# Hybrid layer: chunked gated recurrence in parallel with latent attention

A Trainium2 kernel in Tile, and a series of changes to it. Each change is traced through the code, then its result is given.

The layer runs a list of small operations, `PROGRAM`, which holds the recurrence over two halves of 512 tokens, and then attention and the output projection. `stage_a` normalises and transposes the input into a high part `uH` and a low part `uL`, and `proj` multiplies both by weights that `load_w` splits the same way. For each of four head-pair blocks `prep` and `units` build the chunk matrices, `inverse` and `finish` invert the triangular ones, and `chain` carries the state over eight chunks of 64 tokens. PSUM is shared through the tags `pj` with four slots and `wk` and `ch` with two each, while SBUF tags are reused by many tiles. The scheduler derives the semaphores from tile accesses, and `issue_after` with `BEHIND` adds edges from earlier operations to later ones.

## The inputs

The reference program's inputs, by name, type and shape:

~~~text
x: float32 [1, 1024, 1024]
positions: int32 [1, 1024]
norm_pre_g: float32 [1, 1024]
w_in: float32 [1, 1024, 3136]
mla_q_norm_g: float32 [1, 256]
mla_w_uq: float32 [1, 256, 768]
mla_kv_norm_g: float32 [1, 128]
mla_w_ukv: float32 [1, 128, 1024]
rw_mu: float32 [1, 1664]
rw_w0: float32 [1, 512]
rw_w2: float32 [1, 64, 512]
rw_a0: float32 [1, 512]
rw_a2: float32 [1, 64, 512]
rw_k_k: float32 [1, 512]
rw_k_a: float32 [1, 512]
rw_r_k: float32 [1, 8, 64]
rw_ln_g: float32 [1, 512]
rw_ln_b: float32 [1, 512]
w_out: float32 [1, 1024, 1024]
norm_post_g: float32 [1, 1024]
~~~

## The kernel

This version passes the check below. Parts that the changes do not touch are left out, as marked.

~~~python
import contextlib
import math
import concourse.bass as bass
import concourse.tile as tile
from concourse import mybir
F32 = mybir.dt.float32
F32R = mybir.dt.float32r
BF16 = mybir.dt.bfloat16
I32 = mybir.dt.int32
AF = mybir.ActivationFunctionType
ALU = mybir.AluOpType
AX = mybir.AxisListType
PSUM = bass.MemoryType.PSUM
DRAM = bass.MemoryType.DRAM
T = 1024
D = 1024
HALF = 512
CH = 64
NCH = HALF // CH
CO_R, CO_K, CO_V, CO_X, CO_Z = 448, 960, 1472, 1984, 2112
EPS = 1e-6
GN_EPS = 64e-5
LAM = math.exp(-0.5)
SCALE = 192 ** -0.5
V_MU_R, V_MU_K, V_MU_V, V_MU_X = 0, 4, 8, 12
V_W0, V_A0, V_KK, V_KA, V_RK, V_LG, V_LB = 13, 17, 21, 25, 29, 33, 37
V_PRE, V_QG, V_KVG = 41, 49, 51
NV = 52
C_ID, C_MA, C_CA, C_BO, C_CE, C_IF = 0, 128, 256, 384, 512, 640
NC_ = 672
TWO_PI_PARTS = (6.28125, 0.001934051513671875, 1.2552365660667419e-06, 1.5893254712295857e-08)
def hymba_layer(tc, *args):
    with tc.block(name="layer", schedule_with_timeline_sim=True):
        layer(tc, *args)
def layer(tc, x, pos, w_in, w_out, w_uq, w_ukv, vecs, w2, a2, consts, post_g, out):
    nc = tc.nc
    V, S, G, PE, SP = nc.vector, nc.scalar, nc.gpsimd, nc.tensor, nc.sync
    uid = [0]
    def alloc(pool, shape, tag, dt=F32, bufs=None):
        uid[0] += 1
        kw = {} if bufs is None else {"bufs": bufs}
        return pool.tile(list(shape), dt, tag=tag, name=f"{tag}_{uid[0]}", **kw)
    def rstd(ss, scale):
        G.tensor_scalar(ss, ss, scale, EPS, ALU.mult, ALU.add)
        return G.tensor_tensor(ss, ss, mhalf[:, 0:ss.shape[-1]], ALU.pow)
    def bc(ap, shape):
        return ap.to_broadcast(list(shape))
    with tc.tile_pool(name="sb", bufs=1) as cp, \
            tc.tile_pool(name="psum", bufs=2, space=PSUM) as PP, \
            tc.tile_pool(name="dr", bufs=1, space=DRAM) as dp:
        def pj(shape=(128, 512)):
            return alloc(PP, shape, "pj", bufs=4)
        def wk(shape=(128, 512)):
            return alloc(PP, shape, "wk", bufs=2)
        def chp(shape=(128, 512)):
            return alloc(PP, shape, "ch", bufs=2)
        cst = alloc(cp, (128, NC_), "cst")
        vec = alloc(cp, (128, NV), "vec")
        def load_x(t):
            xh = [alloc(cp, (128, 512), tag) for tag in (("v", "sq"), ("sg", "cs"), ("a", "k"), ("kf", "r"))[t % 4]]
            for i in range(2):
                SP.dma_start(xh[i], x[t * 128:(t + 1) * 128, i * 512:(i + 1) * 512])
            return xh
# ... lines 64 to 68 left out
        causal = cst[:, C_CA:C_CA + 128]
        bones = cst[:, C_BO:C_BO + 128]
        center = cst[:, C_CE:C_CE + 128]
        invf = cst[:, C_IF:C_IF + 32]
# ... lines 73 to 103 left out
        E = locals()
# ... lines 105 to 107 left out
        for op in " ".join(PROGRAM).split():
            name = op.rstrip("0123456789")
            with contextlib.ExitStack() as stack:
                for first in BEHIND.get(op, "").split():
                    for ins in done[first]:
                        stack.enter_context(tc.issue_after(ins.ins))
                done[op] = ops[name](*(int(i) for i in op[len(name):]))
PROGRAM = (
    "A0 X0 Z00 P00 E00 B Z01 P01 E01 Z02 P02 E02 P03 E03 I0 M0 Z03 Z04 Z05 Y06 A1 F0 C0 N00 G00 N01 G01 T0 X1",
    "P10 Z10 E10 Z11 P11 E11 Z12 P12 E12 P13 E13 I1 F1 C1 N10 G10 N11 G11 M1 Z13 T1 W Z14 Z15 Z16 Z17 U K J Q0",
    "Q1 Q2 Q3 S",
)
BEHIND = {"X0": "A0", "F0": "A1", "Z11": "C0", "K": "F1", "S": "U", "B": "E00"}
def recurrence(tc, E):
    nc = tc.nc
    V, S, G, PE, SP = nc.vector, nc.scalar, nc.gpsimd, nc.tensor, nc.sync
    alloc, bc = E["alloc"], E["bc"]
    vec, omm, oka, hka, nkk, hwa, hln, plast, Sst = (
        E[k] for k in ("vec", "omm", "oka", "hka", "nkk", "hwa", "hln", "plast", "Sst"))
    ident, maskA, bones, center, scmask, id2 = (E[k] for k in ("ident", "maskA", "bones", "center", "scmask", "id2"))
    epst, x, w_in, w2, a2 = (E[k] for k in ("epst", "x", "w_in", "w2", "a2"))
    zs, yrw, cTd, krd, bvd = (E[k] for k in ("zs", "yrw", "cTd", "krd", "bvd"))
    P1, pj, wk, chp = E["cp"], E["pj"], E["wk"], E["chp"]
    def col(c):
        return vec[:, c:c + 1]
    ev = (slice(0, 64), slice(64, 128))
    le = [(l, e) for l in range(2) for e in range(2)]
    uH = alloc(P1, (128, 8, HALF), "uH", F32R)
    uL = alloc(P1, (128, 8, HALF), "uL", F32R)
    def stage_a(h):
        first = None
        for pr in range(2):
            xs = []
            for q in range(2):
                t = h * 4 + pr * 2 + q
                xh = E["xs"].pop(t, None) or E["load_x"](t)
                ss = alloc(P1, (128, 2), "ss1", bufs=4)
                for i in range(2):
# ... lines 146 to 149 left out
                for i in range(2):
                    if h:
                        S.activation(xh[i], xh[i], AF.Copy, scale=ss[:, 0:1])
                    else:
                        V.tensor_scalar(xh[i], xh[i], ss[:, 0:1], 1.0, ALU.mult, ALU.mult)
                xs.append(xh)
            for k2 in range(4):
                ps = pj((128, 2, 256))
                for kk in range(2):
                    kb = k2 * 2 + kk
                    for q in range(2):
                        turned = PE.transpose(ps[:, kk, q * 128:(q + 1) * 128], xs[q][kb // 4][:, (kb % 4) * 128:(kb % 4 + 1) * 128], ident)
                for kk in range(2):
                    kb = k2 * 2 + kk
                    sl = slice(pr * 256, pr * 256 + 256)
                    S.activation(uH[:, kb, sl], ps[:, kk], AF.Copy, scale=col(V_PRE + kb))
                    V.scalar_tensor_tensor(uL[:, kb, sl], ps[:, kk], col(V_PRE + kb),
                                           uH[:, kb, sl].bitcast(F32), ALU.mult, ALU.subtract)
            first = first or turned
        return norm, first
    keys = [None]
    def load_w(src, shape):
        wf = alloc(P1, shape, "wf", bufs=3)
        SP.dma_start(wf, src)
        w_ = alloc(P1, (shape[0], 2) + shape[1:], "w", F32R, bufs=2)
        wh, wl = w_[:, 0], w_[:, 1]
        S.copy(wh, wf)
        n = shape[1]
        for i in range(0, n, max(1, n // 4)):
            sl = slice(i, i + max(1, n // 4))
            if shape[2] > 256:
                for j in range(0, shape[2], 224):
                    js = slice(j, j + 224)
                    G.tensor_tensor(wl[:, sl, js], wf[:, sl, js], wh[:, sl, js].bitcast(F32), ALU.subtract)
            else:
                G.tensor_tensor(wl[:, sl], wf[:, sl], wh[:, sl].bitcast(F32), ALU.subtract)
        return wh, wl
    def proj(c0):
        wh, wl = load_w(w_in[:, c0:c0 + 128].rearrange("(k p) n -> p k n", p=128), (128, 8, 128))
        ps = pj()
        n = 0
        for kb in range(8):
            for w_, u_ in ((wh, uH), (wh, uL), (wl, uH)):
                keys[0] = PE.matmul(ps, w_[:, kb], u_[:, kb], start=(n == 0), stop=(n == 23))
                n += 1
        return ps
    def shifted(ps, vi, tag, bufs):
        o = alloc(P1, (128, 512), tag, bufs=bufs)
        S.activation(o, ps, AF.Copy, scale=omm[:, vi:vi + 1])
        V.scalar_tensor_tensor(o[:, 1:512], ps[:, 0:511], col(vi), o[:, 1:512], ALU.mult, ALU.add)
        S.activation(o[:, 0:1], plast[:, vi:vi + 1], AF.Identity, bias=o[:, 0:1], scale=col(vi))
        S.copy(plast[:, vi:vi + 1], ps[:, 511:512])
        return o
    def lora_load():
        lorat = alloc(P1, (128, 4, 512), "lora", F32R)
        lora.update(w=(lorat[:, 0], lorat[:, 1]), a=(lorat[:, 2], lorat[:, 3]))
        for nm, src in (("w", w2), ("a", a2)):
            wf = alloc(P1, (128, 512), "wf", bufs=3)
            SP.dma_start(wf[0:64], src)
            SP.dma_start(wf[64:128], src)
            wh, wl = lora[nm]
            G.tensor_scalar(wh, wf, 1.0, 1.0, ALU.mult, ALU.mult)
            G.tensor_tensor(wl, wf, wh.bitcast(F32), ALU.subtract)
    def lora_in(h):
        px = shifted(proj(CO_X), V_MU_X, "v", 1)
        th = alloc(P1, (128, 512), "sq")
        S.activation(th[0:64], px[0:64], AF.Tanh)
        xw = alloc(P1, (128, 512), "xw", F32R)
        xa = alloc(P1, (128, 512), "xa", F32R)
        V.tensor_copy(xw[0:64], th[0:64])
        V.tensor_tensor(xw[64:128], th[0:64], xw[0:64].bitcast(F32), ALU.subtract)
        V.tensor_copy(xa[64:128], px[64:128])
        V.tensor_tensor(xa[0:64], px[64:128], xa[64:128].bitcast(F32), ALU.subtract)
        xx[h] = xw, xa
    def lora_mm(nm, xx, cb):
        wh, wl = lora[nm]
        ps = pj()
        PE.matmul(ps, wh[:, cb * 128:(cb + 1) * 128], xx, start=True, stop=False)
        PE.matmul(ps, wl[:, cb * 128:(cb + 1) * 128], xx, start=False, stop=True)
        return ps
    def half_tiles(h):
        AB = alloc(P1, (128, 2, 2, NCH, 128), "AB")
        gs = [dict(
            LS=alloc(P1, (128, 2, NCH, 2, 128), "LS", bufs=2),
            BK=alloc(P1, (128, 2, NCH, 2, 64), "BK", bufs=2),
            AB=AB[:, :, g],
            SV=alloc(P1, (128, NCH, 2, 2, 64), "SV", bufs=2),
        ) for g in range(2)]
        return dict(
            g=gs, AB=AB,
            Dg=alloc(P1, (128, 4, NCH), "Dg", bufs=2),
            sa=alloc(E["dp"], (2, 2, 2, 2, NCH, 32, 32), f"sa{h}"),
        )
    def prep(h, xx, cb, gt):
        LS, Dg = gt["g"][cb // 2]["LS"][:, cb % 2], gt["Dg"][:, cb]
        xw, xa = xx
        pk = proj(CO_K + cb * 128) if (h, cb) == (0, 0) else None
        if pk is not None:
            stack = tc.issue_after(keys[0].ins)
        else:
            stack = contextlib.nullcontext()
        with stack:
            pw = lora_mm("w", xw, cb)
        sg = alloc(P1, (128, NCH, 65), "sg")
        G.memset(sg[:, :, 0:1], 0.0)
        S.activation(sg[:, :, 1:65], pw.rearrange("p (c t) -> p c t", t=64), AF.Tanh, bias=hwa[:, cb:cb + 1], scale=0.5)
        G.tensor_scalar(sg[:, :, 1:65], sg[:, :, 1:65], 0.5, 0.5, ALU.mult, ALU.add)
        pa = lora_mm("a", xa, cb)
        a = alloc(P1, (128, 512), "a")
        S.activation(a, pa, AF.Tanh, bias=hwa[:, 4 + cb:5 + cb], scale=0.5)
        cs = alloc(P1, (128, NCH, 65), "cs")
        V.tensor_tensor_scan(cs.rearrange("p c t -> p (c t)"), scmask, sg.rearrange("p c t -> p (c t)"),
                             0.0, ALU.mult, ALU.add)
        Ed = sg
        S.activation(Ed, cs, AF.Exp, scale=-LAM)
        Ei = cs[:, :, 1:65]
        S.activation(Ei, Ei, AF.Exp, scale=LAM)
        V.tensor_copy(Dg, Ed[:, :, 64])
        k = shifted(proj(CO_K + cb * 128) if pk is None else pk, V_MU_K + cb, "k", 1)
        sq = alloc(P1, (128, 512), "sq")
        S.activation(sq, k, AF.Square, scale=col(V_KK + cb))
        kf = alloc(P1, (128, 512), "kf")
        G.tensor_scalar(kf, a, hka[:, cb:cb + 1], oka[:, cb:cb + 1], ALU.mult, ALU.add)
        V.tensor_tensor(kf, k, kf, ALU.mult)
        aE = a
        V.scalar_tensor_tensor(aE.rearrange("p (c t) -> p c t", t=64), a.rearrange("p (c t) -> p c t", t=64), 1.0, Ei,
                               ALU.add, ALU.mult)
        pl = alloc(P1, (128, NCH, 3, 64), "pl")
        k3 = k.rearrange("p (c t) -> p c t", t=64)
        V.scalar_tensor_tensor(pl[:, :, 1], k3, nkk[:, cb:cb + 1], aE.rearrange("p (c t) -> p c t", t=64),
                               ALU.mult, ALU.mult)
        kf3 = kf.rearrange("p (c t) -> p c t", t=64)
        V.tensor_tensor(pl[0:64, :, 2], kf3[0:64], Ei[0:64], ALU.mult)
        V.tensor_tensor(pl[64:128, :, 0], kf3[64:128], Ei[64:128], ALU.mult)
        for e in range(2):
            r = slice(e * 64, e * 64 + 64)
            V.scalar_tensor_tensor(LS[r, :, e, 0:64], k3[r], vec[r, V_KK + cb:V_KK + cb + 1], Ed[r, :, 0:64],
                                   ALU.mult, ALU.mult)
        rr = shifted(proj(CO_R + cb * 128), V_MU_R + cb, "r", 1)
        r3 = rr.rearrange("p (c t) -> p c t", t=64)
        for e in range(2):
            r = slice(e * 64, e * 64 + 64)
            V.tensor_tensor(LS[r, :, e, 64:128], r3[r], Ed[r, :, 1:65], ALU.mult)
        rk = alloc(P1, (128, 512), "q")
        V.scalar_tensor_tensor(rk, rr, col(V_RK + cb), kf, ALU.mult, ALU.mult)
        pss = wk((128, 4, 2))
        for w_ in range(4):
            PE.matmul(pss[:, w_], sq[:, w_ * 128:(w_ + 1) * 128], bones[:, 0::64], start=True, stop=True)
        rt = alloc(P1, (128, 4, 2), "rt", bufs=2)
        V.tensor_scalar_max(rt, pss, 1e-24)
        V.reciprocal(rt, rt)
        rn = alloc(P1, (128, NCH), "rn", bufs=2)
        for e in range(2):
            for i in range(2):
                S.copy(rn[e * 64:e * 64 + 64, i::2], rt[i * 64:i * 64 + 64, :, e])
        rs = alloc(P1, (128, NCH, 2), "rs", bufs=2)
        G.memset(rs, 1.0)
        G.tensor_copy(rs[0:64, :, 0], rn[0:64])
        G.tensor_copy(rs[64:128, :, 1], rn[64:128])
        mks = []
        for c4 in range(0, NCH, 4):
            mk = alloc(P1, (128, 4, 128), "st", bufs=2)
            for ci in range(4):
                S.activation(mk[:, ci], maskA, AF.Copy, scale=rn[:, c4 + ci:c4 + ci + 1])
            mks.append(mk)
        v = shifted(proj(CO_V + cb * 128), V_MU_V + cb, "v", 1)
        return dict(rs=rs, mks=mks, rk=rk, v=v, pl=pl)
    def units(h, cb, gt, made):
        l = cb % 2
        LS, BK, AB = (gt["g"][cb // 2][k][:, l] for k in ("LS", "BK", "AB"))
        SV, Dg = gt["g"][cb // 2]["SV"][:, :, :, l], gt["Dg"][:, cb]
        rs, mks, rk, v, pl = (made[k] for k in ("rs", "mks", "rk", "v", "pl"))
        for c4 in range(0, NCH, 4):
            mk = mks[c4 // 4]
            pE = [wk((128, 4, 128)) for _ in range(2)]
            with tc.manual_schedule(engines={PE.engine}):
                for ci in range(4):
                    for e in range(2):
                        PE.matmul(pE[e][:, ci], pl[ev[e], c4 + ci, 1 - e:3 - e].rearrange("p a b -> p (a b)"),
                                  LS[ev[e], c4 + ci, e, :], start=True, stop=True)
            for e in range(2):
                r, o = slice(e * 64, e * 64 + 64), slice(64 - e * 64, 128 - e * 64)
                V.tensor_tensor(AB[r, c4:c4 + 4], pE[e][r], mk[r], ALU.mult)
                V.tensor_tensor(LS[o, c4:c4 + 4, e, :], pE[e][o],
                                bc(maskA[o].unsqueeze(1), (64, 4, 128)), ALU.mult)
        dD = alloc(P1, (128, NCH, 64), "r")
        G.tensor_tensor(dD, bc(id2.unsqueeze(1), (128, NCH, 64)), bc(Dg.unsqueeze(2), (128, NCH, 64)), ALU.mult)
        pB = [wk((128, NCH, 64)) for _ in range(2)]
        with tc.manual_schedule(engines={PE.engine}):
            for c in range(NCH):
                for e in range(2):
                    turned = PE.matmul(pB[e][:, c], pl[ev[e], c, 1 - e:3 - e].rearrange("p a b -> p (a b)"), dD[ev[e], c],
                                       start=True, stop=True)
        for e in range(2):
            V.tensor_tensor(BK[:, :, e], pB[e], bc(rs[:, :, e:e + 1], (128, NCH, 64)), ALU.mult)
        for e in range(2):
            for b in range(2):
                p0 = e * 64 + b * 32
                SP.dma_start(gt["sa"][e, b, l, cb // 2].rearrange("c j t -> j c t"),
                             AB[p0:p0 + 32, :, b * 32:b * 32 + 32])
        pb = pj()
        PE.matmul(pb, bones, rk, start=True, stop=True)
        bv = alloc(P1, (128, 512), "st", bufs=2)
        end = V.tensor_tensor(bv, pb, v, ALU.mult)
        SP.dma_start(bvd[h, cb], bv)
        pv = chp((128, 4, 128))
        for w_ in range(4):
            PE.matmul(pv[:, w_], v[:, w_ * 128:(w_ + 1) * 128], center, start=True, stop=True)
        S.copy(SV[64:128, 0::2, 0, :], pv[0:64, :, 0:64])
        V.tensor_copy(SV[64:128, 1::2, 0, :], pv[64:128, :, 0:64])
        S.copy(SV[0:64, 0::2, 1, :], pv[0:64, :, 64:128])
        V.tensor_copy(SV[0:64, 1::2, 1, :], pv[64:128, :, 64:128])
        return (end,)
    def inverse(h, gt):
        sa = gt["sa"]
        sx = alloc(E["dp"], (2, 2, 2, 2, NCH, 32, 32), f"sx{h}")
        st = alloc(E["dp"], (2, 2, 2, 2, NCH, 32, 32), f"st{h}")
        rows = "e b l g c i j -> (e b l g c) i j"
        XA = alloc(P1, (128, 2, 1024), "XA")
        X = XA[:, 0].rearrange("p (i c) -> p i c", c=32)
        At = XA[:, 1].rearrange("p (i c) -> p i c", c=32)
        SP.dma_start(At, sa.rearrange(rows))
        G.memset(XA[:, 0], 0.0)
        G.memset(XA[:, 0, 0::33], 1.0)
        for j in range(31):
            n, w = 31 - j, j + 1
            tmp = alloc(P1, (128, 256), "tmp")
            t3 = tmp[:, 0:n * w].rearrange("p (n w) -> p n w", w=w)
            V.tensor_tensor(t3, bc(At[:, j, j + 1:32].unsqueeze(2), (128, n, w)),
                            bc(X[:, j, 0:w].unsqueeze(1), (128, n, w)), ALU.mult)
            V.tensor_tensor(X[:, j + 1:32, 0:w], X[:, j + 1:32, 0:w], t3, ALU.add)
        V.tensor_copy(At, X.rearrange("p i c -> p c i"))
        SP.dma_start(sx.rearrange(rows), X)
        SP.dma_start(st.rearrange(rows), At)
        FX = alloc(P1, (128, 2048), "XA")
        X1 = FX[:, 0:1024].rearrange("p (l g c j) -> p l g c j", l=2, g=2, j=32)
        X2T, F = (FX[:, o:o + 512].rearrange("p (g c j) -> p g c j", g=2, j=32) for o in (1024, 1536))
        for e in range(2):
            SP.dma_start(X1[e * 64:e * 64 + 32].rearrange("p l g c j -> p (l g c) j"),
                         sx[e, 0].rearrange("l g c i j -> i (l g c) j"))
        for e, l in ((0, 0), (1, 0), (0, 1), (1, 1)):
            q = (e * 2 + l) * 32
            SP.dma_start(X2T[q:q + 32].rearrange("p g c j -> p (g c) j"), st[e, 1, l].rearrange("g c i j -> i (g c) j"))
        for b in range(2):
            for e in range(2):
                p0 = e * 64 + b * 32
                SP.dma_start(gt["AB"][p0:p0 + 32, :, :, :, b * 32:b * 32 + 32].rearrange("p l g c j -> p (l g c) j"),
                             st[e, b].rearrange("l g c i j -> i (l g c) j"))
        gt["XF"] = X1, X2T, F
    def finish(h, gt):
        X1, X2T, F = gt["XF"]
        for g in range(2):
            AB = gt["g"][g]["AB"]
            pF = chp((128, NCH, 32))
            for c in range(NCH):
                for l, e in le:
                    q = (e * 2 + l) * 32
                    r = slice(e * 64, e * 64 + 32)
                    PE.matmul(pF[q:q + 32, c], AB[r, l, c, 32:64], X1[r, l, g, c], start=True, stop=True)
            V.tensor_copy(F[:, g], pF)
            for l in range(2):
                pG = chp((128, NCH, 32))
                for c in range(NCH):
                    for e in range(2):
                        q = slice((e * 2 + l) * 32, (e * 2 + l) * 32 + 32)
                        PE.matmul(pG[e * 64:e * 64 + 32, c], F[q, g, c], X2T[q, g, c], start=True, stop=True)
                ends = (V.tensor_copy(AB[0:32, l, :, 32:64], pG[0:32]), S.copy(AB[64:96, l, :, 32:64], pG[64:96]))
        return ends
    def chain(h, gt):
        for g in range(2):
            for e in range(2):
                G.tensor_copy(gt["g"][g]["SV"][ev[e], 0, e], Sst[ev[e], 2 * g:2 * g + 2])
        parts = [tuple(gt["g"][g][k] for k in ("LS", "BK", "AB", "SV")) +
                 (Sst[:, 2 * g:2 * g + 2], gt["Dg"][:, 2 * g:2 * g + 2]) for g in range(2)]
        for c in range(NCH):
            pY = wk((128, 2, 2, 64))
            pcs = [chp((128, 3, 2, 64)) for _ in range(2)]
            Rs = [alloc(P1, (128, 2, 64), "Rs", bufs=2) for _ in range(2)]
            SD = [alloc(P1, (128, 2, 64), "SD", bufs=2) for _ in range(2)]
            for (LS, BK, AB, SV, St, Dg), pc, R_, D_ in zip(parts, pcs, Rs, SD):
                for l, e in le:
                    PE.matmul(pc[ev[e], 0, l], LS[:, l, c, e, 0:64], SV[:, c, e, l], start=(l == 0), stop=False,
                              skip_group_check=True)
                S.copy(R_, pc[:, 0])
                for e in range(2):
                    G.tensor_tensor(D_[ev[e]], SV[ev[e], c, e], bc(Dg[ev[e], :, c:c + 1], (64, 2, 64)), ALU.mult)
            for g, (LS, BK, AB, SV, St, Dg) in enumerate(parts):
                for l, e in le:
                    PE.matmul(pY[ev[e], g, l], LS[:, l, c, e, 64:128], SV[:, c, e, l], start=(g == 0 and l == 0), stop=False,
                              skip_group_check=True)
            for (LS, BK, AB, SV, St, Dg), pc, R_ in zip(parts, pcs, Rs):
                for l, e in le:
                    PE.matmul(pc[ev[e], 1, l], AB[ev[e], l, c, 0:64], R_[ev[e], l], start=False, stop=False,
                              skip_group_check=True)
                S.copy(SV[ev[0], c, 0], pc[ev[0], 1])
                V.tensor_copy(SV[ev[1], c, 1], pc[ev[1], 1])
            for (LS, BK, AB, SV, St, Dg), pc, D_ in zip(parts, pcs, SD):
                for l, e in le:
                    PE.matmul(pc[ev[e], 2, l], BK[:, l, c, e], SV[:, c, e, l], start=False, stop=True, skip_group_check=True)
                for e in range(2):
                    dst = SV[ev[e], c + 1, e] if c + 1 < NCH else St[ev[e]]
                    V.tensor_tensor(dst, pc[ev[e], 2], D_[ev[e]], ALU.add)
            for g, (LS, BK, AB, SV, St, Dg) in enumerate(parts):
                for l, e in le:
                    end = PE.matmul(pY[ev[e], g, l], AB[ev[e], l, c, 64:128], SV[ev[e], c, e, l], start=False,
                                    stop=True, skip_group_check=True)
            for g in range(2):
                S.copy(parts[g][3][:, c, 0], pY[:, g])
        return (end,)
    def group_norm(h, g, gt):
        y, sq = gt["g"][g]["SV"][:, :, 0], gt["g"][g]["SV"][:, :, 1]
        ss = alloc(P1, (128, NCH, 2), "gss", bufs=2)
        for c4 in range(0, NCH, 4):
            cs = slice(c4, c4 + 4)
            S.activation(sq[:, cs], y[:, cs], AF.Square)
            V.tensor_reduce(ss[:, cs], sq[:, cs], axis=AX.X, op=ALU.add)
        G.tensor_scalar(ss, ss, 1.0 / 64, GN_EPS, ALU.mult, ALU.add)
        G.tensor_tensor(ss, ss, bc(E["mhalf"][:, 0:1].unsqueeze(2), (128, NCH, 2)), ALU.pow)
        for c4 in range(0, NCH, 4):
            cs = slice(c4, c4 + 4)
            V.tensor_tensor(y[:, cs], y[:, cs], bc(ss[:, cs].unsqueeze(3), (128, 4, 2, 64)), ALU.mult)
        for l in range(2):
            for e in range(2):
                SP.dma_start(sq[ev[l], :, e], bvd[h, 2 * g + l, ev[e]].rearrange("p (c t) -> p c t", t=64))
    def outputs(h, g, gt):
        SV = gt["g"][g]["SV"]
        pT = [chp((128, NCH, 64)) for _ in range(2)]
        with tc.manual_schedule(engines={PE.engine}):
            for c in range(NCH):
                for e in range(2):
                    PE.transpose(pT[e][:, c], SV[ev[e], c, 0].rearrange("p l v -> p (l v)"), ident[ev[e], ev[e]])
        for e in range(2):
            o = SV[:, :, 1, e]
            V.scalar_tensor_tensor(o, pT[e], hln[:, 2 * g + e:2 * g + e + 1], o, ALU.mult, ALU.add)
            b = (2 * g + e) * 128
            SP.dma_start(yrw[b:b + 128, h * HALF:(h + 1) * HALF].rearrange("p (c t) -> p c t", t=64), o)
    def mla_in(h):
        pss = [pj((128, 448)) for _ in range(4)]
        for k2 in range(4):
            wh, wl = load_w(w_in[k2 * 256:(k2 + 1) * 256, 0:448].rearrange("(k p) n -> p k n", p=128), (128, 2, 448))
            for t in range(4):
                tk = slice(t * 128, (t + 1) * 128)
                for kk in range(2):
                    kb = k2 * 2 + kk
                    PE.matmul(pss[t], uH[:, kb, tk], wh[:, kk], start=(kb == 0), stop=False, skip_group_check=True)
                    PE.matmul(pss[t], uH[:, kb, tk], wl[:, kk], start=False, stop=False, skip_group_check=True)
                    PE.matmul(pss[t], uL[:, kb, tk], wh[:, kk], start=False, stop=(kb == 7), skip_group_check=True)
        cqs = []
        for t in range(4):
            cq = alloc(P1, (128, 384), "cq", bufs=4)
            kr = alloc(P1, (128, 64), "kr", bufs=2)
            ss = alloc(P1, (128, 2), "mss", bufs=4)
            junk = alloc(P1, (128, 1024), "q", BF16)
            S.activation(junk[:, 0:256], pss[t][:, 0:256], AF.Square, accum_out=ss[:, 0:1])
            S.activation(junk[:, 256:384], pss[t][:, 256:384], AF.Square, accum_out=ss[:, 1:2])
            S.copy(kr, pss[t][:, 384:448])
            S.copy(cq, pss[t][:, 0:384])
            SP.dma_start(krd[h, :, t], kr)
            G.tensor_scalar(ss[:, 0:1], ss[:, 0:1], 0.5, 1.0, ALU.mult, ALU.mult)
            E["rstd"](ss, 1.0 / 128)
            cqs.append((cq, ss))
        return cqs
    def mla_tail(h, cqs):
        for t, (cq, ss) in enumerate(cqs):
            S.activation(cq[:, 0:256], cq[:, 0:256], AF.Copy, scale=ss[:, 0:1])
            S.activation(cq[:, 256:384], cq[:, 256:384], AF.Copy, scale=ss[:, 1:2])
            ps = pj((128, 3, 128))
            for b in range(3):
                PE.transpose(ps[:, b], cq[:, b * 128:(b + 1) * 128], ident)
            cT = cq.rearrange("p (b t) -> p b t", t=128)
            cL = alloc(P1, (128, 3, 128), ("xw", "xa")[t % 2])
            S.copy(cT.bitcast(F32R), ps)
            V.tensor_tensor(cL.bitcast(F32R), ps, cT, ALU.subtract)
            tk = slice(t * 128, (t + 1) * 128)
            SP.dma_start(cTd[h, :, 0, :, tk], cT)
            SP.dma_start(cTd[h, :, 1, :, tk], cL)
    def zgate(h, b0, b1):
        for b in range(b0, b1):
            ps = proj(CO_Z + b * 128)
            zt = alloc(P1, (128, 512), "st", bufs=2)
            S.activation(zt, ps, AF.Silu)
            SP.dma_start(zs[b * 128:(b + 1) * 128, h * HALF:(h + 1) * HALF], zt)
    def zgate2(h, b0):
        ws = [load_w(w_in[:, CO_Z + b * 128:CO_Z + b * 128 + 128].rearrange("(k p) n -> p k n", p=128), (128, 8, 128))
              for b in (b0, b0 + 1)]
        pss = [pj(), pj()]
        for i in range(2):
            tk = slice(i * 256, i * 256 + 256)
            for (wh, wl), ps in zip(ws, pss):
                n = 0
                for kb in range(8):
                    for w_, u_ in ((wh, uH), (wh, uL), (wl, uH)):
                        PE.matmul(ps[:, tk], w_[:, kb], u_[:, kb, tk], start=(n == 0), stop=(n == 23))
                        n += 1
        for b, ps in zip((b0, b0 + 1), pss):
            zt = alloc(P1, (128, 512), "st", bufs=2)
            S.activation(zt, ps, AF.Silu)
            SP.dma_start(zs[b * 128:(b + 1) * 128, h * HALF:(h + 1) * HALF], zt)
    lora, xx, gts, cqs, made = {}, {}, {}, {}, {}
    def op_a(h):
        return stage_a(h)
    def op_x(h):
        if h == 0:
            lora_load()
        lora_in(h)
    def op_p(h, cb):
        if cb == 0:
            gts[h] = half_tiles(h)
        made[h, cb] = prep(h, xx[h], cb, gts[h])
    def op_e(h, cb):
        return units(h, cb, gts[h], made[h, cb])
    def op_m(h):
        cqs[h] = mla_in(h)
# ... lines 563 to 568 left out
def attention(tc, E):
    nc = tc.nc
    V, S, G, PE, SP = nc.vector, nc.scalar, nc.gpsimd, nc.tensor, nc.sync
# ... lines 572 to 574 left out
    zs, yrw, cTd, krd = (E[k] for k in ("zs", "yrw", "cTd", "krd"))
    P2, pj, wk, chp = E["cp"], E["pj"], E["wk"], E["chp"]
    def split(dst_h, dst_l, src, eng_h=None, eng_l=None):
        if eng_h is S:
            S.copy(dst_h, src)
        else:
            G.tensor_scalar(dst_h, src, 1.0, 1.0, ALU.mult, ALU.mult)
        (eng_l or V).tensor_tensor(dst_l, src, dst_h.bitcast(F32), ALU.subtract)
    def scaled(dst_h, dst_l, src, c):
        G.tensor_scalar(src, src, vec[:, c:c + 1], 1.0, ALU.mult, ALU.mult)
        S.copy(dst_h, src)
        G.tensor_tensor(dst_l, src, dst_h.bitcast(F32), ALU.subtract)
    identr = causalr = sint = cost = None
    cqH = cqL = ckH = ckL = uqH = uqL = ukH = ukL = krT = None
    def op_b():
        nonlocal identr, causalr, sint, cost
        identr = alloc(P2, (128, 128), "identr", F32R)
        causalr = alloc(P2, (128, 128), "causalr", F32R)
        S.copy(identr, ident)
        S.copy(causalr, causal)
        posi = alloc(P2, (128, 8), "posi", I32)
        SP.dma_start(posi, pos)
# ... lines 597 to 604 left out
        MAGIC = 12582912.0
# ... lines 606 to 610 left out
        def wrap(dst, src, off):
            V.tensor_scalar_add(dst, src, off)
            V.tensor_scalar(kq, dst, math.pi, -2 * math.pi, ALU.is_gt, ALU.mult)
            V.tensor_tensor(dst, dst, kq, ALU.add)
            V.tensor_scalar(kq, dst, -math.pi, 2 * math.pi, ALU.is_lt, ALU.mult)
            V.tensor_tensor(dst, dst, kq, ALU.add)
            V.tensor_scalar(dst, dst, 3.1415925, -3.1415925, ALU.min, ALU.max)
            S.activation(dst, dst, AF.Sin)
        wrap(sint, ang, 0.0)
        wrap(cost, ang, math.pi / 2)
    def op_w():
        nonlocal uqH, uqL
        uqH = alloc(P2, (128, 2, 768), "pl", F32R)
        uqL = alloc(P2, (128, 2, 768), "lora", F32R)
        for kb in range(2):
            for i in range(2):
                sl = slice(i * 384, (i + 1) * 384)
                wf = alloc(P2, (128, 384), "cq", bufs=4)
                SP.dma_start(wf, w_uq[kb * 128:(kb + 1) * 128, sl])
                scaled(uqH[:, kb, sl], uqL[:, kb, sl], wf, V_QG + kb)
# ... lines 631 to 646 left out
    def op_k():
# ... lines 648 to 652 left out
        rope(kro, krt, cost, sint)
        kh = alloc(P2, (128, 8, 64), "kf")
        krT = alloc(P2, (128, 2, T), "XA", F32R)
        S.copy(kh.bitcast(F32R), kro)
        V.tensor_tensor(kro, kro, kh, ALU.subtract)
        for p_, src in enumerate((kh, kro)):
            for t4 in range(2):
                ps = pj((64, 512))
                for t in range(4):
                    PE.transpose(ps[:, t * 128:(t + 1) * 128], src[:, t4 * 4 + t], ident)
                S.copy(krT[0:64, p_, t4 * 512:(t4 + 1) * 512], ps)
                V.tensor_copy(krT[64:128, p_, t4 * 512:(t4 + 1) * 512], ps)
    def rope(dst, src, cs, sn):
        tt = alloc(P2, (128, 512), "xw")
        t1, t2 = (tt[:, i * 256:i * 256 + 256] for i in range(2))
        if len(src.shape) == 4:
            t1, t2 = (t_.rearrange("p (u h c) -> p u h c", u=src.shape[1], c=32) for t_ in (t1, t2))
        else:
            t1, t2 = (t_.rearrange("p (h c) -> p h c", c=32) for t_ in (t1, t2))
        for d0, s0, s1, op in ((0, 0, 32, ALU.subtract), (32, 32, 0, ALU.add)):
            V.tensor_tensor(t1, src[..., s0:s0 + 32], cs, ALU.mult)
            V.tensor_tensor(t2, src[..., s1:s1 + 32], sn, ALU.mult)
            V.tensor_tensor(dst[..., d0:d0 + 32], t1, t2, op)
    qrT = {}
    def op_q(t2):
# ... lines 678 to 688 left out
        if t2 == 0:
            for hd, tags in enumerate((("a", "sq"), ("k", "sg"), ("kf", "r"), ("cs", "v"))):
                qrT[hd] = [alloc(P2, (128, 512), tag, F32R) for tag in tags]
        qo = alloc(P2, (128, 8, 64), "xa")
        cs_, sn_ = (bc(x_[:, t2 * 2:t2 * 2 + 2].unsqueeze(2), (128, 2, 4, 32)) for x_ in (cost, sint))
        rope(qo.rearrange("p (u h) c -> p u h c", h=4), ps, cs_, sn_)
# ... lines 695 to 697 left out
        for u in range(2):
# ... lines 699 to 702 left out
            for hd in range(4):
                S.copy(qrT[hd][t // 4][:, (t % 4) * 128:(t % 4) * 128 + 128], pt[:, hd])
    yT = []
    def project(hd):
        if hd % 2:
            qk = alloc(P2, (128, 2, 2, T), "LS", F32R, bufs=2)
            qT, kT = qk[:, 0], qk[:, 1]
        else:
            qT, kT = (alloc(P2, (128, 2, T), "w", F32R, bufs=2) for _ in range(2))
        c0 = hd * 192
        for t2 in range(2):
# ... lines 714 to 724 left out
            for n, (l_, r_) in enumerate(((ukH, ckH), (ukH, ckL), (ukL, ckH))):
                PE.matmul(ps, l_[:, k0:k0 + 128], r_[:, sl], start=(n == 0), stop=(n == 2))
            S.copy(kT[:, 0, sl], ps)
            V.tensor_tensor(kT[:, 1, sl], ps, kT[:, 0, sl].bitcast(F32), ALU.subtract)
        return qT, kT
# ... lines 730 to 776 left out
    def turn(i, pr, PH, PL):
        for b0 in range(0, i + 1, 4):
            nb = min(4, i + 1 - b0)
            pt = wk((128, 4, 128))
            for j in range(nb):
                PE.transpose(pt[:, j], pr[:, (b0 + j) * 128:(b0 + j + 1) * 128], ident)
            o = slice((i % 2) * 128, (i % 2) * 128 + 128)
            S.copy(PH[:, b0:b0 + nb, o], pt[:, 0:nb])
            V.tensor_tensor(PL[:, b0:b0 + nb, o], pt[:, 0:nb], PH[:, b0:b0 + nb, o].bitcast(F32), ALU.subtract)
# ... lines 786 to 800 left out
    def load_wo(kb0, n, tag, bufs, *engs):
        w_ = alloc(P2, (128, n, 2, D), tag, F32R, bufs=bufs)
        for kk in range(n):
            kb = kb0 + kk
            wf = alloc(P2, (128, D), ("pl", "lora")[kb % 2])
            SP.dma_start(wf, w_out[kb * 128:kb * 128 + 128])
            for i in range(2):
                sl = slice(i * 512, (i + 1) * 512)
                split(w_[:, kk, 0, sl], w_[:, kk, 1, sl], wf[:, sl], S, engs[i])
            wo[kb] = (w_[:, kk, 0], w_[:, kk, 1])
    lows = []
    def rw_in(t):
        tk = slice(t * 128, (t + 1) * 128)
        yw = alloc(P2, (128, 4, 128), ("q", "k")[t % 2])
        SP.dma_start(yw, yrw[:, tk].rearrange("(c p) t -> p c t", p=128))
        zw = alloc(P2, (128, 4, 128), ("xw", "xa")[t % 2])
        SP.dma_start(zw, zs[HALF:, tk].rearrange("(c p) t -> p c t", p=128))
        for cb in range(4):
            V.scalar_tensor_tensor(yw[:, cb], yw[:, cb], hln[:, 4 + cb:5 + cb], zw[:, cb], ALU.add, ALU.mult)
        w_ = lows[0][:, t % 2, 0:4].rearrange("p a (b c) -> p (a b c)", c=128).rearrange("p (a b c) -> p a b c", a=2, c=128)
        split(w_[:, 0], w_[:, 1], yw, S, G)
        return w_
    def mla_part(t):
        w_ = alloc(P2, (128, 2, 4, 128), "BK", F32R, bufs=2)
        for i in range(2):
            hs = slice(i * 2, i * 2 + 2)
            split(w_[:, 0, hs], w_[:, 1, hs], yT[i][:, :, t * 128:t * 128 + 128], S, G)
        return w_
    def out_mm(po, w_, k0):
        for nb in range(2):
            ns = slice(nb * 512, (nb + 1) * 512)
            for k in range(4):
                oH, oL = wo[(4 if k0 == 0 else 0) + k]
                for n, (l_, r_) in enumerate(((w_[:, 0, k], oH), (w_[:, 0, k], oL), (w_[:, 1, k], oH))):
                    PE.matmul(po[nb], l_, r_[:, ns], start=(k0 == 0 and k == 0 and n == 0),
                              stop=(k0 == 4 and k == 3 and n == 2), skip_group_check=True)
    qkv = [None] * 4
    def op_j():
        qkv[0] = project(0)
# ... lines 840 to 894 left out
INV_FREQ = [
# ... lines 896 to 919 left out
    def cols(v):
        return np.asarray(v).reshape(-1, 128).T
# ... lines 922 to 936 left out
def kernel(**inputs):
# ... lines 938 to 944 left out
    for name, a in _arrays(inputs).items():
        a = _np.ascontiguousarray(a)
        arrays[f"in_{name}_dram"] = a
        args.append(nc.dram_tensor(f"in_{name}_dram", a.shape, _mybir.dt.from_np(a.dtype), kind="ExternalInput").ap())
    o = nc.dram_tensor("out_0_dram", (T, D), _mybir.dt.float32, kind="ExternalOutput").ap()
# ... lines 950 to 954 left out
~~~

## The check

Each version is built for the chip and then run in the instruction-level simulator with its race detector on. The run must end, and the outputs must be finite and agree with the reference within bounds. A version can fail by a data race (a PSUM bank conflict among them), a semaphore race, a deadlock, NaN or inf, wrong values, a read of memory that it has not written, or a refusal by the build. The simulator fills memory that was never written with NaN and refuses most reads of bytes that still belong to an earlier tile. Tile gives a tile its slot at its first write; tiles of one tag take their slots in the order in which the code first writes them, while other ready work may be reordered; a deadlock over slots is found when the kernel is built.

## Change 1, to the kernel above

~~~diff
--- before.py
+++ after.py
@@ -292,7 +292,7 @@
             V.tensor_tensor(LS[r, :, e, 64:128], r3[r], Ed[r, :, 1:65], ALU.mult)
         rk = alloc(P1, (128, 512), "q")
         V.scalar_tensor_tensor(rk, rr, col(V_RK + cb), kf, ALU.mult, ALU.mult)
-        pss = wk((128, 4, 2))
+        pss = (wk if (h, cb) == (1, 0) else chp)((128, 4, 2))
         for w_ in range(4):
             PE.matmul(pss[:, w_], sq[:, w_ * 128:(w_ + 1) * 128], bones[:, 0::64], start=True, stop=True)
         rt = alloc(P1, (128, 4, 2), "rt", bufs=2)
@@ -319,14 +319,16 @@
         LS, BK, AB = (gt["g"][cb // 2][k][:, l] for k in ("LS", "BK", "AB"))
         SV, Dg = gt["g"][cb // 2]["SV"][:, :, :, l], gt["Dg"][:, cb]
         rs, mks, rk, v, pl = (made[k] for k in ("rs", "mks", "rk", "v", "pl"))
+        pairs = []
         for c4 in range(0, NCH, 4):
             mk = mks[c4 // 4]
             pE = [wk((128, 4, 128)) for _ in range(2)]
             with tc.manual_schedule(engines={PE.engine}):
                 for ci in range(4):
                     for e in range(2):
-                        PE.matmul(pE[e][:, ci], pl[ev[e], c4 + ci, 1 - e:3 - e].rearrange("p a b -> p (a b)"),
+                        pair = PE.matmul(pE[e][:, ci], pl[ev[e], c4 + ci, 1 - e:3 - e].rearrange("p a b -> p (a b)"),
                                   LS[ev[e], c4 + ci, e, :], start=True, stop=True)
+            pairs.append(pair)
             for e in range(2):
                 r, o = slice(e * 64, e * 64 + 64), slice(64 - e * 64, 128 - e * 64)
                 V.tensor_tensor(AB[r, c4:c4 + 4], pE[e][r], mk[r], ALU.mult)
@@ -348,7 +350,8 @@
                 SP.dma_start(gt["sa"][e, b, l, cb // 2].rearrange("c j t -> j c t"),
                              AB[p0:p0 + 32, :, b * 32:b * 32 + 32])
         pb = pj()
-        PE.matmul(pb, bones, rk, start=True, stop=True)
+        with tc.issue_after(pairs[0].ins) if (h, cb) == (0, 0) else contextlib.nullcontext():
+            PE.matmul(pb, bones, rk, start=True, stop=True)
         bv = alloc(P1, (128, 512), "st", bufs=2)
         end = V.tensor_tensor(bv, pb, v, ALU.mult)
         SP.dma_start(bvd[h, cb], bv)
@@ -398,22 +401,23 @@
         gt["XF"] = X1, X2T, F
     def finish(h, gt):
         X1, X2T, F = gt["XF"]
+        pF = chp((128, 2, NCH, 32))
         for g in range(2):
-            AB = gt["g"][g]["AB"]
-            pF = chp((128, NCH, 32))
             for c in range(NCH):
                 for l, e in le:
                     q = (e * 2 + l) * 32
                     r = slice(e * 64, e * 64 + 32)
-                    PE.matmul(pF[q:q + 32, c], AB[r, l, c, 32:64], X1[r, l, g, c], start=True, stop=True)
-            V.tensor_copy(F[:, g], pF)
-            for l in range(2):
-                pG = chp((128, NCH, 32))
+                    PE.matmul(pF[q:q + 32, g, c], gt["g"][g]["AB"][r, l, c, 32:64], X1[r, l, g, c], start=True, stop=True)
+        V.tensor_copy(F, pF)
+        for l in range(2):
+            AB = gt["AB"][:, l]
+            pG = chp((128, 2, NCH, 32))
+            for g in range(2):
                 for c in range(NCH):
                     for e in range(2):
                         q = slice((e * 2 + l) * 32, (e * 2 + l) * 32 + 32)
-                        PE.matmul(pG[e * 64:e * 64 + 32, c], F[q, g, c], X2T[q, g, c], start=True, stop=True)
-                ends = (V.tensor_copy(AB[0:32, l, :, 32:64], pG[0:32]), S.copy(AB[64:96, l, :, 32:64], pG[64:96]))
+                        PE.matmul(pG[e * 64:e * 64 + 32, l, c], F[q, g, c], X2T[q, g, c], start=True, stop=True)
+            ends = (V.tensor_copy(AB[0:32, :, :, 32:64], pG[0:32]), S.copy(AB[64:96, :, :, 32:64], pG[64:96]))
         return ends
     def chain(h, gt):
         for g in range(2):
@@ -517,7 +521,7 @@
             for b in range(3):
                 PE.transpose(ps[:, b], cq[:, b * 128:(b + 1) * 128], ident)
             cT = cq.rearrange("p (b t) -> p b t", t=128)
-            cL = alloc(P1, (128, 3, 128), ("xw", "xa")[t % 2])
+            cL = alloc(P1, (128, 3, 128), (("xw", "xa", "q", "st"), ("kf", "r", "sq", "v"))[h][t], bufs=2 if (h, t) == (0, 3) else None)
             S.copy(cT.bitcast(F32R), ps)
             V.tensor_tensor(cL.bitcast(F32R), ps, cT, ALU.subtract)
             tk = slice(t * 128, (t + 1) * 128)
~~~

The change moves most `pss` tiles to `chp`, queues one `pb` matmul behind `pairs[0]`, batches both groups in `finish`, and gives `cL` new tags. Two things are to be checked: whether each new `cL` tag has a slot that comes free in the order of first writes, and whether every block of `pG` copied into `AB` was written by the matmuls of its own `g` and `l`.

`mla_tail` writes each `cL` in one `V.tensor_tensor` and reads it in one DMA to `cTd[h, :, 1, :, tk]`. `T0` stands in `PROGRAM` after `E03` and before `X1` and `P10`, so the users of the older `xw`, `xa`, `q` and `st` tiles stand before it. `T1` stands after `E13` and before `K` and `Q0`, which frees `kf`, `r`, `sq` and `v` likewise. Every slot wait of a `cL`, and of the next tile on its tag, points backwards in the code, so the tags hold.

In `finish`, `AB = gt["AB"][:, l]` leaves the axes g, c and column, so axis 1 of `pG` must be g. The matmul writes `pG[e * 64:e * 64 + 32, l, c]`. With l = 0 the 16 matmuls of g = 0 and the 16 of g = 1 all fill block 0. Block 1, 256 of the 512 columns, is never written.

`V.tensor_copy(AB[0:32, :, :, 32:64], pG[0:32])` reads both blocks. The slot is one of two `ch` banks that earlier `chp` tiles used, so block 1 still belongs to an earlier tile and the read is refused. The loss of g = 0's product is a second fault, but it only spoils values that are compared after the run.

Verdict: it reads memory that it has not written, or goes out of bounds.

Result: the version read memory that it had not written, or went out of bounds.

~~~text
RuntimeError: Attempt to read data for psum tensor ch_346_2160 (id: 87) accessed memory that's potentially conflicting with
  - ch_233_1436 (line 42, 
~~~

## Change 2, to the kernel above

~~~diff
--- before.py
+++ after.py
@@ -319,14 +319,16 @@
         LS, BK, AB = (gt["g"][cb // 2][k][:, l] for k in ("LS", "BK", "AB"))
         SV, Dg = gt["g"][cb // 2]["SV"][:, :, :, l], gt["Dg"][:, cb]
         rs, mks, rk, v, pl = (made[k] for k in ("rs", "mks", "rk", "v", "pl"))
+        pairs = []
         for c4 in range(0, NCH, 4):
             mk = mks[c4 // 4]
             pE = [wk((128, 4, 128)) for _ in range(2)]
             with tc.manual_schedule(engines={PE.engine}):
                 for ci in range(4):
                     for e in range(2):
-                        PE.matmul(pE[e][:, ci], pl[ev[e], c4 + ci, 1 - e:3 - e].rearrange("p a b -> p (a b)"),
+                        pair = PE.matmul(pE[e][:, ci], pl[ev[e], c4 + ci, 1 - e:3 - e].rearrange("p a b -> p (a b)"),
                                   LS[ev[e], c4 + ci, e, :], start=True, stop=True)
+            pairs.append(pair)
             for e in range(2):
                 r, o = slice(e * 64, e * 64 + 64), slice(64 - e * 64, 128 - e * 64)
                 V.tensor_tensor(AB[r, c4:c4 + 4], pE[e][r], mk[r], ALU.mult)
@@ -517,7 +519,7 @@
             for b in range(3):
                 PE.transpose(ps[:, b], cq[:, b * 128:(b + 1) * 128], ident)
             cT = cq.rearrange("p (b t) -> p b t", t=128)
-            cL = alloc(P1, (128, 3, 128), ("xw", "xa")[t % 2])
+            cL = alloc(P1, (128, 3, 128), (("xw", "xa", "q", "st"), ("kf", "r", "sq", "v"))[h][t], bufs=2 if (h, t) == (0, 3) else None)
             S.copy(cT.bitcast(F32R), ps)
             V.tensor_tensor(cL.bitcast(F32R), ps, cT, ALU.subtract)
             tk = slice(t * 128, (t + 1) * 128)
~~~

The change keeps the last matmul of each `pE` round in a list `pairs` and spreads the `cL` tiles of `mla_tail` over eight tags, four for each half. Two things are to be checked: whether each tag's slot comes free for `cL` without a cycle of waits among first writes, and whether `alloc` passes each tag the same `bufs` as that tag's other tiles.

Each `cL` has one writer, `V.tensor_tensor(cL.bitcast(F32R), ps, cT, ALU.subtract)`, and one reader, the DMA to `cTd[h, :, 1, :, tk]`. For half 0 the entry `T0` follows `E03`: `lora_mm` has read `xw` and `xa`, the `pb` matmul has read `rk` in `q`, and the two `mk` tiles that fill `st` between a `P` and its `E` are used up. `junk` in `q` and the `bv` and `zt` tiles in `st` are finished by code before `T0` too. The next tiles of these tags come at `X1` and `P10`. For half 1 the entry `T1` follows `E13`, whose `dD` is in `r` and which reads `v` last; `kf` and `sq` end in `P13`. `K` and `Q0` come after. Each wait that the new tags add points from later code to earlier code. The kernel already has a wait the other way, of `zt` in `Z10` for the `mk` readers in `E10`, but those readers do not need that `zt`, so no circle closes.

`alloc` passes `bufs` only when it is given, and the pool has `bufs=1`. `mk`, `bv` and `zt` ask for `st` with `bufs=2`, and so does `cL` at (0, 3). The other seven tags hold one buffer. At 384 fp32 a `cL` fits slots of 512. The list `pairs` only keeps returned values and emits no instruction.

Verdict: it passes the check.

Result: the version passed the check.

## Change 3, to the kernel above

~~~diff
--- before.py
+++ after.py
@@ -265,7 +265,7 @@
         Ei = cs[:, :, 1:65]
         S.activation(Ei, Ei, AF.Exp, scale=LAM)
         V.tensor_copy(Dg, Ed[:, :, 64])
-        k = shifted(proj(CO_K + cb * 128) if pk is None else pk, V_MU_K + cb, "k", 1)
+        k = shifted(proj(CO_K + cb * 128), V_MU_K + cb, "k", 1)
         sq = alloc(P1, (128, 512), "sq")
         S.activation(sq, k, AF.Square, scale=col(V_KK + cb))
         kf = alloc(P1, (128, 512), "kf")
@@ -338,8 +338,8 @@
         with tc.manual_schedule(engines={PE.engine}):
             for c in range(NCH):
                 for e in range(2):
-                    turned = PE.matmul(pB[e][:, c], pl[ev[e], c, 1 - e:3 - e].rearrange("p a b -> p (a b)"), dD[ev[e], c],
-                                       start=True, stop=True)
+                    PE.matmul(pB[e][:, c], pl[ev[e], c, 1 - e:3 - e].rearrange("p a b -> p (a b)"), dD[ev[e], c],
+                              start=True, stop=True)
         for e in range(2):
             V.tensor_tensor(BK[:, :, e], pB[e], bc(rs[:, :, e:e + 1], (128, NCH, 64)), ALU.mult)
         for e in range(2):
~~~

The change makes `prep` call `proj` for `k` in every block, including the one where `pk` was already projected, and drops the name `turned` in `units`. Two things are to be checked: whether the `pj` slot of a `pk` that is written but not read comes free for later tiles, and whether the `w` and `wf` slots serve the added `load_w` without a deadlock.

At (0, 0) `pk = proj(CO_K + cb * 128)` fills a `pj` tile with 24 matmuls, and after the change nothing reads it. A tile is released when all its accessors are done, and here the accessors are those 24 matmuls. The `pj` tiles of this `prep` are first written in the order `pk`, `pw`, `pa`, then those of k, r and v. With four slots a later tile such as the r tile can take the slot of `pk`, which needs only matmuls that stand earlier. `keys[0].ins` is taken before the second `proj` replaces `keys[0]`, so the edge to `lora_mm` still starts at the last `pk` matmul.

The added `load_w` takes one of three `wf` slots and one of two `w` slots. `S.copy` and `G.tensor_tensor` read `wf` inside that call, and the 24 matmuls of the same `proj` read `w`. Each tile is therefore finished by code before the next `load_w`, and the waits that the call adds point backwards.

The second `proj` uses the same weight columns and the same `uH` and `uL`, so k is unchanged. `shifted` runs once for k, so `plast` is updated once. In `units` the name `turned` had no reader.

Verdict: it passes the check.

Result: the version passed the check.

## Change 4, on top of change 2

~~~diff
--- before.py
+++ after.py
@@ -292,7 +292,7 @@
             V.tensor_tensor(LS[r, :, e, 64:128], r3[r], Ed[r, :, 1:65], ALU.mult)
         rk = alloc(P1, (128, 512), "q")
         V.scalar_tensor_tensor(rk, rr, col(V_RK + cb), kf, ALU.mult, ALU.mult)
-        pss = wk((128, 4, 2))
+        pss = (wk if (h, cb) == (1, 0) else chp)((128, 4, 2))
         for w_ in range(4):
             PE.matmul(pss[:, w_], sq[:, w_ * 128:(w_ + 1) * 128], bones[:, 0::64], start=True, stop=True)
         rt = alloc(P1, (128, 4, 2), "rt", bufs=2)
@@ -350,7 +350,8 @@
                 SP.dma_start(gt["sa"][e, b, l, cb // 2].rearrange("c j t -> j c t"),
                              AB[p0:p0 + 32, :, b * 32:b * 32 + 32])
         pb = pj()
-        PE.matmul(pb, bones, rk, start=True, stop=True)
+        with tc.issue_after(pairs[0].ins) if (h, cb) == (0, 0) else contextlib.nullcontext():
+            PE.matmul(pb, bones, rk, start=True, stop=True)
         bv = alloc(P1, (128, 512), "st", bufs=2)
         end = V.tensor_tensor(bv, pb, v, ALU.mult)
         SP.dma_start(bvd[h, cb], bv)
~~~

The change takes `pss` from `chp` instead of `wk` in all blocks but one, and in the first block queues the `pb` matmul behind `pairs[0]`. Two things are to be checked: whether the two `ch` slots come free for `pss` in the order of first writes, and whether the edge from `pairs[0]` to the `pb` matmul closes no cycle with the waits on `pj` and `wk` slots.

`pss` is written by four matmuls of two columns each and read only by `V.tensor_scalar_max(rt, pss, 1e-24)` in the same `prep`. `pv` is read by the four copies that end `units`. In the first half the `ch` tag is first written as `pss`, `pv`, `pss`, `pv` through `P00` to `E03`, so each tile waits at most for a slot of an earlier tile, whose readers stand earlier. `finish` copies each `pF` and `pG` before the next `chp`, `chain` empties its two `pcs` in their own step, and `outputs` reads both `pT`. No more than two `ch` tiles are alive at any point of `recurrence`, and at (1, 0) `pss` stays on `wk`.

`pairs[0]` is the last of the eight matmuls of the first round, c4 = 0, and the `pb` matmul stands after it in the same `units` call on the same engine. It needs the two `wk` slots of `pE`, and `pl` and `LS` from `prep`. None of these depends on `pb` or on a later `pj` tile. The edge therefore points forward in code and closes no cycle. `pb` still reads the same `bones` and `rk`.

Verdict: it passes the check.

Result: the version passed the check.

## Change 5, on top of change 4

~~~diff
--- before.py
+++ after.py
@@ -401,22 +401,23 @@
         gt["XF"] = X1, X2T, F
     def finish(h, gt):
         X1, X2T, F = gt["XF"]
+        pF = chp((128, 2, NCH, 32))
         for g in range(2):
-            AB = gt["g"][g]["AB"]
-            pF = chp((128, NCH, 32))
             for c in range(NCH):
                 for l, e in le:
                     q = (e * 2 + l) * 32
                     r = slice(e * 64, e * 64 + 32)
-                    PE.matmul(pF[q:q + 32, c], AB[r, l, c, 32:64], X1[r, l, g, c], start=True, stop=True)
-            V.tensor_copy(F[:, g], pF)
+                    PE.matmul(pF[q:q + 32, g, c], gt["g"][g]["AB"][r, l, c, 32:64], X1[r, l, g, c], start=True, stop=True)
+        V.tensor_copy(F, pF)
+        for g in range(2):
+            AB = gt["g"][g]["AB"]
+            pG = chp((128, 2, NCH, 32))
             for l in range(2):
-                pG = chp((128, NCH, 32))
                 for c in range(NCH):
                     for e in range(2):
                         q = slice((e * 2 + l) * 32, (e * 2 + l) * 32 + 32)
-                        PE.matmul(pG[e * 64:e * 64 + 32, c], F[q, g, c], X2T[q, g, c], start=True, stop=True)
-                ends = (V.tensor_copy(AB[0:32, l, :, 32:64], pG[0:32]), S.copy(AB[64:96, l, :, 32:64], pG[64:96]))
+                        PE.matmul(pG[e * 64:e * 64 + 32, g, c], F[q, g, c], X2T[q, g, c], start=True, stop=True)
+            ends = (V.tensor_copy(AB[0:32, :, :, 32:64], pG[0:32]), S.copy(AB[64:96, :, :, 32:64], pG[64:96]))
         return ends
     def chain(h, gt):
         for g in range(2):
~~~

The change makes `finish` gather both groups in one `pF` with a single copy to `F`, and both values of `l` in one `pG` per group with one pair of copies. Two things are to be checked: whether `pF` and `F` agree in layout across `g`, `c` and the columns, and whether every block of `pG` copied into `AB` holds the product for that block's `l`.

`F` is `FX[:, 1536:2048]` seen as g = 2, c = 8, j = 32, and `pF` is `(128, 2, NCH, 32)`, 512 fp32 and one bank. The matmuls fill all four quadrants q for each g and c. Rows 0 feed quadrants 0 and 1, and rows 64 feed 2 and 3. `V.tensor_copy(F, pF)` agrees.

`pG` is now one bank for both values of `l`. At g = 0, l = 0, c = 7, e = 0 the operands start at partition 0 and the output is `pG[0:32, 0, 7]`. After the e = 1 matmul comes l = 1, c = 0, e = 0, with operands at partition 32 and output `pG[0:32, 0, 0]`. These are two row tiles, 32 columns each, in one bank and quadrant. No copy stands between them, and neither waits for the other. The Trainium skill's page on PSUM says that different row tiles cannot access one bank at the same time and that software must order them. The two writes race, on a chip too.

The index `g` is a second fault: l = 1 overwrites l = 0, and block 1 - g stays unwritten. It would show at the copies, which follow the colliding matmuls.

Verdict: it fails with a data race.

Result: the version failed with a data race.

~~~text
PsumBankConflict: PSUM bank conflict (core 0): PE WRITE(ch_346_2160) and the earlier PE WRITE(ch_346_2160) both use PSUM bank 5, partitions 0-31, and nothing orders them: the earlier instruction is PE instruction #979 and engine PE is only synchronized with PE instructions through #948. PSUM collision: two Tensor Engine matmuls from different row tiles (stationary operands at SBUF partitions 0 and 32, tiling mode 32x32) write the same PSUM bank quadrant (partitions 0-31 and 0-31) without ordering. The PE array runs different row tiles of one tiling mode concurrently; on trn2 this is NRT error 1004 (PSUM_COLLISION) at 4 or more fp32 columns per matmul and silently wrong sums at 1-2 columns. Order the two with a semaphore wait, or put them on different banks. (neuron-cc's scheduler fences such pairs, in a pass concourse does not run; Tile serializes the accesses to each PSUM bank.)
[cut]
~~~
